# Transformer block: attention, retention, feed-forward, convolution and compressed attention

A Trainium2 kernel in Tile, and a series of changes to it. Each change is traced through the code, then its result is given.

The kernel takes one sequence of 512 rows and 1024 columns through a chain of unrolled jobs: attention with retention, a feed-forward part, a convolution part and a final compressed-attention part. TensorE multiplies operands that are split into a high and a low part and accumulates in PSUM; ScalarE and VectorE move results out, and GpSimd takes elementwise work and some DMAs. Generators in `bg` and `fill` and closures in `later` place secondary instructions between those of the main jobs. Tiles come from tagged pools with a fixed number of slots, and semaphores follow from the tracked accesses to each tile. The last job normalises the residual: `rsqrt` returns -8192 times the reciprocal root, and the factor `RS` = -1/8192 cancels that.

## The inputs

The reference program's inputs, by name, type and shape:

~~~text
x: float32 [1, 512, 1024]
norm1_g: float32 [1, 1024]
w_in: float32 [1, 1024, 12800]
q_norm_g: float32 [1, 12, 128]
k_norm_g: float32 [1, 12, 128]
ret_gn_g: float32 [1, 2048]
ret_gn_b: float32 [1, 2048]
w_proj_a: float32 [1, 512, 1024]
w_proj_b: float32 [1, 2048, 1024]
w_out: float32 [1, 1024, 1024]
norm2_g: float32 [1, 1024]
w_up: float32 [1, 1024, 4096]
w_down: float32 [1, 4096, 1024]
a_norm_2: float32 [1, 1024]
a_w_in_2: float32 [1, 1024, 8192]
a_conv_w_2: float32 [1, 3, 2048]
a_w_out_2: float32 [1, 2048, 1024]
kv_norm_2: float32 [1024]
w_kv_2: float32 [1024, 1536]
cmp_pos_k_2: float32 [32, 64]
cmp_w1_k_2: float32 [2048, 256]
cmp_w2_k_2: float32 [256, 64]
cmp_pos_v_2: float32 [32, 64]
cmp_w1_v_2: float32 [2048, 256]
cmp_w2_v_2: float32 [256, 64]
b_norm_2: float32 [1, 1024]
b_w_in_2: float32 [1, 1024, 2096]
b_w_out_2: float32 [1, 1024, 1024]
final_norm_2: float32 [1024]
~~~

## The kernel

This version passes the check below. Parts that the changes do not touch are left out, as marked.

~~~python
import math
from collections import deque
from contextlib import ExitStack
import numpy as np
import concourse.bass as bass
import concourse.tile as tile
from concourse import mybir
from concourse._compat import with_exitstack
from concourse.masks import make_identity
F32 = mybir.dt.float32
F32R = mybir.dt.float32r
BF16 = mybir.dt.bfloat16
I32 = mybir.dt.int32
AF = mybir.ActivationFunctionType
ALU = mybir.AluOpType
AX = mybir.AxisListType
PSUM = bass.MemoryType.PSUM
DRAM = bass.MemoryType.DRAM
S = 512
D = 1024
NEG = -1e30
EPS = 1e-6
RS = -1.0 / 8192
RATE = (3.2, 1.7, 1.7, 2.0)
import os
VEC = {}
# ... lines 27 to 31 left out
NVEC = sum(v[1] for v in VEC.values())
class Weights:
    def __init__(self, nc, pool, ahead=1, ahead_dma=2):
        self.nc, self.pool = nc, pool
        self.plan, self.raws, self.ready = [], deque(), deque()
        self.n_dma = self.n_split = self.n_out = 0
        self.ahead, self.ahead_dma = ahead, ahead_dma
        self.todo, self.lazy, self.sub = deque(), False, nc.vector
    def raws_in(self, pool, bufs):
        while self.raws:
            self._split()
        self.raw_pool, self.raw_bufs = pool, bufs
    def _dma(self):
# ... lines 45 to 49 left out
        for j in range(0, nk, kt):
            raw = self.raw_pool.tile([128, 1024], F32, tag="raw", name="raw", bufs=self.raw_bufs)
# ... lines 52 to 61 left out
    def _split(self):
# ... lines 63 to 66 left out
        for j, raw in parts:
            wh, wl = (
                self.pool.tile([128, 1024], F32R, tag=t, name=t, bufs=4)[:, :kt * n].rearrange("p (k c) -> p k c", k=kt)
# ... lines 70 to 88 left out
    def step(self, n=1):
        for _ in range(n):
            if self.todo:
                self.todo.popleft()()
    def get(self):
        self.n_out += 1
        self.step(len(self.todo))
        while self.n_dma < min(self.n_out + self.ahead_dma, len(self.plan)):
            self._dma()
        while self.n_split < min(self.n_out + self.ahead, len(self.plan)):
            self._split()
        return self.ready.popleft()
@with_exitstack
def block_kernel(ctx, tc, I, out):
    nc = tc.nc
    V, A, G, PE = nc.vector, nc.scalar, nc.gpsimd, nc.tensor
    P = 128
    cp = ctx.enter_context(tc.tile_pool(name="cp", bufs=1))
    wp = ctx.enter_context(tc.tile_pool(name="wp", bufs=4))
    st = ctx.enter_context(tc.tile_pool(name="st", bufs=4))
    dr = ctx.enter_context(tc.tile_pool(name="dr", bufs=1, space=DRAM))
    psg = ctx.enter_context(tc.tile_pool(name="psg", bufs=4, space=PSUM))
    psa = ctx.enter_context(tc.tile_pool(name="psa", bufs=1, space=PSUM))
    xin = I["x"][0].rearrange("(t p) d -> p t d", p=P)
    vec = cp.tile([P, NVEC], F32, name="vec")
    A.dma_start(out=vec, in_=I["vecs"])
    ident = cp.tile([P, P], F32, name="ident")
    make_identity(nc, ident)
    def vcol(name, a=None, b=None):
        o, n = VEC[name]
        return vec[:, o + (a or 0):o + (n if b is None else b)]
    ws = Weights(nc, wp)
    bg = deque()
    def tick(n=1):
        for _ in range(n):
            while bg:
                try:
                    next(bg[0])
                    break
                except StopIteration:
                    bg.popleft()
    def finish(gen):
        while gen in bg:
            tick()
    def rsqrt(dst, src, n, by=V):
        a = st.tile([P, 24], F32, tag="rs_a", name="rs_a")[:, :n]
        V.tensor_single_scalar(a.bitcast(I32), src.bitcast(I32), 1, op=ALU.logical_shift_right)
        V.tensor_scalar(dst.bitcast(I32), a.bitcast(I32), -1, 0x5F3759DF, op0=ALU.mult, op1=ALU.add)
        for c in (1.0, -2.0, 16.0):
            if n == 1:
                by.tensor_scalar(a, dst, src, dst, op0=ALU.mult, op1=ALU.mult)
            else:
                V.tensor_mul(a, dst, dst)
                V.tensor_mul(a, a, src)
            if n == 1:
                by.tensor_scalar(dst, a, -3.0 * c * c, dst, op0=ALU.add, op1=ALU.mult)
            else:
                V.scalar_tensor_tensor(dst, a, -3.0 * c * c, dst, op0=ALU.add, op1=ALU.mult)
    def split_T(dst_h, dst_l, t, src, gain=None):
        for b in range(2):
            ps = psa.tile([P, 4, P], F32, tag="tr", name="tr", bufs=2)
            for k in range(4):
                PE.transpose(ps[:, k], src[:, (4 * b + k) * P:(4 * b + k + 1) * P], ident)
            oh = dst_h[:, 4 * b:4 * b + 4, t * P:(t + 1) * P]
            ol = dst_l[:, 4 * b:4 * b + 4, t * P:(t + 1) * P]
            if gain is None:
                A.activation(oh, ps, AF.Copy)
                V.tensor_sub(ol, ps, oh.bitcast(F32))
            else:
                y = rp.tile([P, 4, P], F32, tag="gx", name="gx", bufs=2)
                g = vcol(gain, 4 * b, 4 * b + 4)
                V.tensor_tensor(y, ps, g[:, :, None].to_broadcast([P, 4, P]), op=ALU.mult)
                A.activation(oh, y, AF.Copy)
                V.tensor_sub(ol, y, oh.bitcast(F32))
    def norm(src, xs, scale=None, by=V):
        v = st.tile([P, 1], F32, tag="msq", name="msq")
        A.activation(xs, src, AF.Square, scale=1.0 if scale is None else scale, accum_out=v)
        V.tensor_scalar(v, v, 1.0 / D, EPS, op0=ALU.mult, op1=ALU.add)
        r = st.tile([P, 1], F32, tag="rstd", name="rstd")
        rsqrt(r, v, 1, by)
        if scale is not None:
            by.tensor_tensor(r, r, scale, op=ALU.mult)
        V.tensor_scalar(xs, src, r, RS, op0=ALU.mult, op1=ALU.mult)
    late = []
    def arrive(t, xs, gain=None):
        x = cur["x"]
        if t < 2:
            late.append(lambda: split_T(*x, t, xs, gain))
        else:
            split_T(*x, t, xs, gain)
    def mm3(ps, lh, ll, rh, rl, start, stop, check=True):
        PE.matmul(ps, lh, rh, start=start, stop=False, skip_group_check=not check)
        PE.matmul(ps, lh, rl, start=False, stop=False, skip_group_check=not check)
        PE.matmul(ps, ll, rh, start=False, stop=stop, skip_group_check=not check)
    def gemm7(op, evac):
        banks = {}
        for name, o, at_ in (("p1", "a11", "g0"), ("p7", "s3", "g1"), ("p4", "a22", "g1"), ("p5", "s1", "os"),
# ... lines 186 to 188 left out
            if new:
                banks[at_] = [psa.tile([P, 512], F32, tag=at_[i], name="g") if at_ == "os" else
                              psg.tile([P, 512], F32, tag="g", name="g") for i in range(2)]
# ... lines 192 to 198 left out
    def st_unit(w, k0, c0, sums):
        d = {f"w{a + 1}{b + 1}": (w, k0 + 512 * a, 4, [(c0 + 512 * b, 512)], None) for a in range(2) for b in range(2)}
        d.update({n: (sums[n], 0, 4, [(0, 512)], None) for n in sums})
        return [d[n] for n in ("w11", "t3", "t4", "t1", "t2", "w21", "w22")]
    def st_sums(w, k0, c0):
        q = {(a, b): w[k0 + 512 * a:k0 + 512 * a + 512, c0 + 512 * b:c0 + 512 * b + 512]
             for a in range(2) for b in range(2)}
        t = {n: dr.tile([512, 512], F32, name=f"{n}_{len(st_names)}") for n in ("t1", "t2", "t3", "t4")}
        st_names.append(0)
        def put(n, src):
            return lambda: G.dma_start(out=t[n], in_=src)
        def add(n, src):
            return lambda: G.dma_start(out=t[n], in_=src, accum_op=ALU.add)
        return t, [put("t1", q[0, 0]), put("t3", q[0, 1]), add("t1", q[0, 1]), add("t3", q[1, 1]),
                   put("t2", t["t1"]), add("t2", q[1, 1]), put("t4", t["t2"]), add("t4", q[1, 0])]
    def operands(make, hold, first, h, r0, r1, scratch):
        def put(name, src):
            if h == 0:
                hold[name] = [make(name, x) for x in "hl"]
            hi, lo = (x[:, 2 * h:2 * h + 2] for x in hold[name])
            A.activation(hi, src, AF.Copy)
            V.tensor_sub(lo, src, hi.bitcast(F32))
# ... lines 221 to 236 left out
        put("s4", s2)
    def acc7(u, first, last, done, before=False):
        res = cur["res"]
        lo, hi = slice(0, 512), slice(512, 1024)
        def add(dst, ps, op=ALU.add):
            V.tensor_tensor(dst, dst, ps, op=op)
        def add_u(i, u):
            add(res[:, 2 + i, hi], u, ALU.subtract)
            add(res[:, 2 + i, lo], u)
            add(res[:, i, hi], u, ALU.subtract)
# ... lines 247 to 270 left out
    def gemm(xs_mode, xk, nu, evac, pace=1, halves=None):
        banks = [psg.tile([P, 512], F32, tag="g", name="g") for _ in range(4)]
# ... lines 273 to 295 left out
    def job(units, fn):
        ws.plan.extend(units)
        jobs.append(fn)
    def U(w, k0, nk, cols, gain=None, per=4):
        return [(w, k0 + 128 * u, min(per, nk), cols, None if gain is None else vcol(gain, u, u + min(per, nk)))
                for u in range(0, nk, per)]
    xp = ctx.enter_context(tc.tile_pool(name="xp", bufs=1))
    def new_x():
        return (xp.tile([P, 8, S], F32R, tag="xh", name="xh"), xp.tile([P, 8, S], F32R, tag="xl", name="xl"))
    cur = {}
    def xk(k):
        return cur["x"][0][:, k], cur["x"][1][:, k]
    fa, fr = ExitStack(), ExitStack()
    rp = fr.enter_context(tc.tile_pool(name="rp", bufs=1))
    ws.raws_in(rp, 4)
    pa = fa.enter_context(tc.tile_pool(name="pa", bufs=1))
    def page(tag, bufs, dt=F32, shape=(P, 4, S)):
        return pa.tile(list(shape), dt, tag=tag, name=tag, bufs=bufs)
    w_in = I["w_in"][0]
    gq = cp.tile([P, 12], F32, name="gq")
    rg2 = cp.tile([P, 32], F32, name="rg2")
# ... lines 317 to 331 left out
    vdram = {g: dr.tile([S, 512], F32, name=f"vdram{g}") for g in (1, 2)}
    sdram = dr.tile([S, 16], F32, name="sdram")
    wdram = dr.tile([S, 8], F32, name="wdram")
    st12 = cp.tile([P, 4, 16], F32, name="st12")
    st0 = cp.tile([P, 4, 8], F32, name="st0")
    w12 = cp.tile([P, 4, 8], F32, name="w12")
    w0 = cp.tile([P, 4, 4], F32, name="w0")
    def qk_block(g, which, col):
        def run():
            raw = page("rk", 2)
            ssq = st.tile([P, 16], F32, tag="ssq", name="ssq")
            at[which, g] = (raw, ssq)
            def evac(t, ps):
                A.activation(raw[:, t], ps, AF.Copy)
                sq = pa.tile([P, 4, P], F32, tag="s2", name="sq", bufs=8)
                A.activation(sq, ps.rearrange("p (h d) -> p h d", h=4), AF.Square)
                V.tensor_reduce(ssq[:, 4 * t:4 * t + 4], sq, axis=AX.X, op=ALU.add)
            gemm(True, xk, 2, evac, 2)
        job(U(w_in, 0, 8, [(col + g * 512, 512)]), run)
    def v_block(g):
        def run():
# ... lines 353 to 355 left out
            def evac(t, ps):
                if g == 0:
                    A.activation(vp_[:, t], ps, AF.Copy)
                else:
                    tmp = pa.tile([P, 512], F32, tag="s2", name="vtmp", bufs=8)
                    A.activation(tmp, ps, AF.Copy)
                    G.dma_start(out=vd[t * P:(t + 1) * P, :], in_=tmp)
# ... lines 363 to 367 left out
    def s2(shape, name, dt=F32):
        return pa.tile(shape, dt, tag="s2", name=name, bufs=8)
    def attn(g):
        tab = pa.tile([P, 4, 256], F32, tag="tab", name="tab", bufs=1)
        n = 256 if g == 0 else 128
        nc.sync.dma_start(out=tab[:, :, :n], in_=I[f"c_alibi{g}"])
        T = {}
        for which in "kq":
            raw, ssq = at.pop((which, g))
            r = st.tile([P, 16], F32, tag="rk16", name="rk16")
# ... lines 378 to 384 left out
            for h in range(4):
                ps = psa.tile([P, 4, P], F32, tag="tr", name="tr", bufs=2)
# ... lines 387 to 401 left out
        for r in range(4):
# ... lines 403 to 411 left out
            for h0 in range(0, 4, hp):
                ps = psa.tile([P, hp, nk * P], F32, tag="s", name="s")
# ... lines 414 to 424 left out
            po = psa.tile([P, 512], F32, tag="o", name="o")
            for kb in range(nk):
                ps = psa.tile([P, 4, P], F32, tag="tr", name="tr", bufs=2)
                for h in range(4):
                    PE.transpose(ps[:, h], sb[h // hp][:, h % hp, kb * P:(kb + 1) * P], ident)
                pt = s2([P, 4, P], "pt")
                V.tensor_copy(pt, ps)
                for h in range(4):
                    PE.matmul(po[:, h * P:(h + 1) * P], pt[:, h], vv[:, k0 // P + kb, h * P:(h + 1) * P],
                              start=kb == 0 and h == 0, stop=kb == nk - 1 and h == 3, skip_group_check=True)
                yield
            A.activation(oo[:, r], po, AF.Copy)
        if g == 2:
            G.dma_start(out=sdram.rearrange("(a r) s -> a r s", r=4), in_=st12)
    def merge():
        sn = cp.tile([P, 4, 16], F32, name="sn")
        G.dma_start(out=sn, in_=sdram.rearrange("(t p) s -> p t s", p=P))
        wn = cp.tile([P, 4, 8], F32, name="wn")
        e = cp.tile([P, 3, 4, 4], F32, name="e3")
        f = cp.tile([P, 4, 4, 4], F32, name="f3")
# ... lines 445 to 460 left out
        G.dma_start(out=wdram.rearrange("(t p) s -> p t s", p=P), in_=wn)
        G.dma_start(out=w12, in_=wdram.rearrange("(a r) s -> a r s", r=4))
        yield
        o0, o1, o2 = (at.pop(("o", g)) for g in range(3))
        oa = page("v", 1)
        oah, oal = page("tk", 2, F32R), page("tk", 2, F32R)
        at["oa"] = (oah, oal)
        for r in range(4):
            a = o1[:, r].rearrange("p (h d) -> p h d", h=4)
            b = o2[:, r].rearrange("p (h d) -> p h d", h=4)
            V.tensor_tensor(a, a, w12[:, r, 0:4, None].to_broadcast([P, 4, P]), op=ALU.mult)
            G.tensor_tensor(b, b, w12[:, r, 4:8, None].to_broadcast([P, 4, P]), op=ALU.mult)
            V.tensor_tensor(a, a, b, op=ALU.add)
            ps = psa.tile([P, 4, P], F32, tag="tr", name="tr", bufs=2)
            for h in range(4):
                PE.transpose(ps[:, h], o1[:, r, h * P:(h + 1) * P], ident)
            A.activation(oa.rearrange("p h (a r) -> p r h a", r=4)[:, r], ps, AF.Copy)
            yield
        for i in range(4):
            a = o0[:, i].rearrange("p (h d) -> p h d", h=4)
            V.tensor_tensor(a, a, w0[:, i, :, None].to_broadcast([P, 4, P]), op=ALU.mult)
            ps = psa.tile([P, 4, P], F32, tag="tr", name="tr", bufs=2)
            for h in range(4):
                PE.transpose(ps[:, h], o0[:, i, h * P:(h + 1) * P], ident)
            sl = slice(i * P, (i + 1) * P)
            V.tensor_tensor(oa[:, :, sl], ps, oa[:, :, sl], op=ALU.add)
            A.activation(oah[:, :, sl], oa[:, :, sl], AF.Copy)
            V.tensor_sub(oal[:, :, sl], oa[:, :, sl], oah[:, :, sl].bitcast(F32))
            yield
    for g in (1, 2, 0):
        qk_block(g, "k", 1536)
        qk_block(g, "q", 0)
        v_block(g)
    def merge_start():
        at["gen"] = merge()
        bg.append(at["gen"])
    job([], merge_start)
    ya = {}
    def gate_a(cb):
        def run():
            y = page("y", 2)
            ya[cb] = y
            gemm(False, xk, 2, lambda i, ps: A.activation(y[:, i], ps, AF.Tanh, scale=0.5), 2)
        job(U(w_in, 0, 8, [(10752 + cb * 512, 512)]), run)
    def proj_a(cb):
        def run():
            finish(at["gen"])
            oah, oal = at["oa"]
            y = ya[cb]
            gemm(False, lambda k: (oah[:, k], oal[:, k]), 1,
                 lambda i, ps: V.scalar_tensor_tensor(y[:, i], y[:, i], 1.0, ps, op0=ALU.add, op1=ALU.mult))
        job(U(I["w_proj_a"][0], 0, 4, [(cb * 512, 512)]), run)
    sums = {}
# ... lines 514 to 519 left out
    def sum_some(n, after):
        if sum_steps:
            tiny = rp.tile([P, 64], F32, tag="tiny", name="tiny", bufs=1)
            guard = G.tensor_copy(tiny[:, 0:1], after[:, 0:1])
            with tc.issue_after(guard.ins):
                for _ in range(min(n, len(sum_steps))):
                    sum_steps.popleft()()
    bacc = rp.tile([P, 8, S], F32, tag="res", name="bacc")
    rt = {}
    def split2(hi, lo, ps):
        A.activation(hi, ps, AF.Copy)
        V.tensor_sub(lo, ps, hi.bitcast(F32))
    def ret_qk(h):
        def run():
            hi, lo = page("rk", 2, F32R), page("rk", 2, F32R)
            rt["qk", h] = (hi, lo)
            gemm(False, xk, 2, lambda i, ps: split2(hi[:, i], lo[:, i], ps))
            sum_some(4, hi[:, 0].bitcast(F32))
        job(U(w_in, 0, 8, [(4608 + h * 256, 256), (5632 + h * 256, 256)]), run)
    def ret_v(h):
        def run():
            hi, lo = page("tk", 2, F32R), page("tk", 2, F32R)
            rt["v", h] = (hi, lo)
            gemm(True, xk, 2, lambda i, ps: split2(hi[:, i], lo[:, i], ps))
            sum_some(4, hi[:, 0].bitcast(F32))
            rt["gen", h] = ret(h)
            bg.append(rt["gen", h])
        job(U(w_in, 0, 8, [(6656 + h * 512, 512)]), run)
    def ret(h):
        qh, ql = rt.pop(("qk", h))
        vh, vl = rt.pop(("v", h))
        dec = pa.tile([P, 4, 256], F32, tag="tab", name="dec", bufs=1).rearrange("p a b -> p (a b)")[:, :512]
# ... lines 552 to 554 left out
        for i in range(4):
            n = S - i * P
            ps = psa.tile([P, 512], F32, tag="s", name="s")[:, :n]
# ... lines 558 to 572 left out
        for t in range(4):
            ps = psa.tile([P, 512], F32, tag="os"[t % 2], name="o")
# ... lines 575 to 577 left out
            bs = st.tile([P, 6], F32, tag="bs", name="bs")
            mv = st.tile([P, 2], F32, tag="mv", name="mv")
            V.bn_stats(bs, ps)
            V.bn_aggr(mv, bs)
            rs = st.tile([P, 1], F32, tag="rs", name="rs")
# ... lines 583 to 596 left out
        for f in range(4):
            ps = psa.tile([P, 4, P], F32, tag="tr", name="tr", bufs=2)
# ... lines 599 to 609 left out
        def run():
            sg = page("o", 3)
            def evac(i, ps):
                A.activation(sg[:, i], ps, AF.Tanh, scale=0.5)
                V.scalar_tensor_tensor(sg[:, i], sg[:, i], 1.0, ps, op0=ALU.add, op1=ALU.mult)
            gemm(False, xk, 2, evac)
            rt["sg", h] = sg
            sum_some(4, sg[:, 0])
# ... lines 618 to 652 left out
            def evac(i, ps):
                t = s2([P, 512], "tb")
                A.activation(t, ps, AF.Tanh, scale=0.5)
                blend(1, i, t)
            gemm(False, xk, 2, evac)
        job(U(w_in, 0, 8, [(11776 + cb * 512, 512)]), run)
    def blend(cb, i, t):
        if i == 0:
            ya["hl", cb] = [page(*(("tk", 2), ("o", 3))[cb], F32R) for _ in range(2)]
        hi, lo = ya["hl", cb]
        V.scalar_tensor_tensor(t, t, 1.0, bacc[:, 4 * cb + i], op0=ALU.add, op1=ALU.mult)
        V.tensor_tensor(t, t, ya[cb][:, i], op=ALU.add)
        A.activation(hi[:, i], t, AF.Copy)
        V.tensor_sub(lo[:, i], t, hi[:, i].bitcast(F32))
# ... lines 667 to 669 left out
    def w_out(cb):
        def run():
            if cb == 0:
                cur["res"] = rp.tile([P, 4, D], F32, tag="res", name="res")
                for t in range(4):
                    nc.scalar.dma_start(out=cur["res"][:, t], in_=xin[:, t])
            def evac(t, ps):
                dst = cur["res"][:, t, cb * 512:(cb + 1) * 512]
                V.scalar_tensor_tensor(dst, ps, 0.5, dst, op0=ALU.mult, op1=ALU.add)
                if cb == 1:
                    if t == 0:
                        cur["x"] = new_x()
                    split_T(*cur["x"], t, cur["res"][:, t], "norm2")
            def yk(k):
                hi, lo = ya["hl", k // 4]
                return hi[:, k % 4], lo[:, k % 4]
# ... lines 686 to 691 left out
    def ffn_start():
        fa.close()
        ff["p"] = fb.enter_context(tc.tile_pool(name="pb", bufs=1))
        ff["u"] = fft("u", (P, 2, 512), "u", 1)
        r2 = ff["r2"] = st.tile([P, 4], F32, tag="r2", name="r2")
        for t in range(4):
            v = st.tile([P, 1], F32, tag="msq", name="msq")
# ... lines 699 to 702 left out
    def fft(name, shape, tag, bufs, dt=F32):
        return ff["p"].tile(list(shape), dt, tag=tag, name=name, bufs=bufs)
    job([], ffn_start)
    def operand_tile(pool, bufs):
        return lambda name, x: pool.tile([P, 4, 256], F32R, tag=name + x, name=name,
                                         bufs=bufs if name in ("a11", "s3") else 1)
    def scratch_tile(pool):
        return lambda: pool.tile([P, 2, 256], F32, tag="sT", name="sT", bufs=3)
# ... lines 711 to 728 left out
            def done(t):
                if t == 2:
                    cur["x"] = new_x()
                if t == 2:
                    ff["xs"] = fft("xs", (P, 2, D), "r0", 1)
                xs = ff["xs"][:, t - 2] if t > 1 else fft("xs", (P, D), "r1", 2)
                norm(cur["res"][:, t], xs, ff["r2"][:, t:t + 1], G)
                arrive(t, xs, "anorm")
                V.tensor_scalar(cur["res"][:, t], cur["res"][:, t], ff["r2"][:, t:t + 1], None, op0=ALU.mult)
# ... lines 738 to 748 left out
    hdram = dr.tile([S, D], F32, name="hdram")
    def conv_start():
        fb.close()
        cv["p"] = fc.enter_context(tc.tile_pool(name="pc", bufs=1))
        cv["u"] = cv["p"].tile([P, 2, 512], F32, name="u")
        cv["taps"] = cv["p"].tile([P, 64], F32, name="taps")
        V.tensor_scalar(cv["taps"][:, :48], vcol("conv"), 0.5, None, op0=ALU.mult)
    job([], conv_start)
    a_in, a_out = I["a_w_in_2"][0], I["a_w_out_2"][0]
    def conv_blocks(j):
        def c_run():
            cv["c", j] = cv["p"].tile([P, 4, S], F32, tag="c", name="c", bufs=3)
            gemm(False, xk, 2, lambda i, ps: A.activation(cv["c", j][:, i], ps, AF.Copy),
                 halves="last" if j == 0 else None)
        def u_run():
            c, taps = cv["c", j], cv["taps"]
            def evac(i, ps):
                vp_ = cv["p"].tile([P, S + 64], F32, tag="vp", name="vp", bufs=2)
# ... lines 767 to 774 left out
        def z_run():
            c = cv["c", j]
            def evac(i, ps):
                s = cv["p"].tile([P, S], F32, tag="s", name="s", bufs=2)
                A.activation(s, ps, AF.Tanh, scale=0.5)
                V.scalar_tensor_tensor(s, s, 1.0, ps, op0=ALU.add, op1=ALU.mult)
                G.tensor_mul(c[:, i], c[:, i], s)
            gemm(False, xk, 2, evac)
# ... lines 783 to 786 left out
            def evac(i, ps):
                V.tensor_mul(c[:, i], ps, c[:, i])
                if i % 2:
                    r0 = cv["c", j - j % 2][:, i - 1:i + 1]
                    operands(operand_tile(cv["p"], 1), cv["y", j // 2], j % 2 == 0, i // 2, r0, c[:, i - 1:i + 1],
                             scratch_tile(cv["p"]))
# ... lines 793 to 797 left out
    def conv_out(m):
        def run():
            def done(t):
                if t == 2:
                    cur["x"] = new_x()
                if t % 2 == 0:
                    cv["xs"] = cv["p"].tile([P, 2, D], F32, tag="c", name="xs", bufs=3)
                norm(cur["res"][:, t], cv["xs"][:, t % 2], None, G)
                arrive(t, cv["xs"][:, t % 2])
                nc.scalar.dma_start(out=hdram[t * P:(t + 1) * P, :], in_=cur["res"][:, t])
# ... lines 808 to 814 left out
    def nsa_start():
# ... lines 816 to 818 left out
        ws.raw_pool = n_["p"] = fd.enter_context(tc.tile_pool(name="pd", bufs=1))
        cm = n_["cmask"] = n_["p"].tile([P, 4, 32], F32, name="cmask")
        rp_ = n_["rope"] = n_["p"].tile([P, 4, 32], F32, name="rope")
        mk = n_["mask"] = n_["p"].tile([P, P], BF16, name="mask")
        ib = n_["ib"] = n_["p"].tile([P, P], BF16, name="ib")
# ... lines 824 to 830 left out
        n_["v"] = n_["p"].tile([P, 4, 2, 4, P], F32R, name="v")
        load_w1("k")
    def t8(name, shape, dt=F32):
        return n_["p"].tile(list(shape), dt, tag="t8", name=name, bufs=8)
    def t4(name, shape, dt=F32):
        return n_["p"].tile(list(shape), dt, tag="t4", name=name, bufs=3)
    def sm(name, shape, dt=F32):
        return n_["p"].tile(list(shape), dt, tag="p", name=name, bufs=8)
    def ms(name, shape, dt=F32):
        return n_["p"].tile(list(shape), dt, tag="ms", name=name, bufs=3)
    def load_w1(nm):
        n_["w1", nm] = []
        for o in range(2):
            w = t8("w1", (P, 8, 256))
            n_["w1", nm].append(w)
            nc.sync.dma_start(out=w, in_=I[f"cmp_w1_{nm}_2"][o * D:(o + 1) * D, :].rearrange("(i p) h -> p i h", p=P))
# ... lines 847 to 850 left out
        def evac(i, ps):
            src = ps.rearrange("p (m two) -> p two m", two=2)
            for e in range(2):
                for o in range(2):
                    dst = ev[64 * o:64 * o + 64, i // 2, 2 * (i % 2) + e]
                    (A.copy if o else V.tensor_copy)(dst, src[64 * e:64 * e + 64, o])
        gemm(False, xk, 2, evac, halves="last")
        bg.append(compress())
    def compress():
        ev = n_["ev"]
        kc = n_["kc"] = n_["p"].tile([P, 4, 2, 32], F32R, name="kc")
        vc = n_["vc"] = n_["p"].tile([P, 4, 2, P], F32, name="vc")
        V.memset(kc.bitcast(F32), 0.0)
        G.memset(vc, 0.0)
        for kv, nm in enumerate("kv"):
# ... lines 866 to 870 left out
            ph = psa.tile([P, 2, 124], F32, tag="o", name="ph")
# ... lines 872 to 890 left out
            if kv == 0:
                pk = psa.tile([P, 4, 31], F32, tag="o", name="pk")
# ... lines 893 to 897 left out
            else:
                pv = psa.tile([P, 4, 64], F32, tag="o", name="pv")
# ... lines 900 to 931 left out
    def gates_run():
        ps = psg.tile([P, 512], F32, tag="g", name="pgate")
        for u in range(2):
            w = ws.get()
            for k in range(4):
                xh_, xl_ = xk(4 * u + k)
                mm3(ps, w[k][0][:, :P], w[k][1][:, :P], xh_, xl_, u == 0 and k == 0, u == 1 and k == 3)
        gt = sm("gt", (48, S))
        A.activation(gt, ps[:48], AF.Tanh, scale=0.5)
        def rest():
            pt = psa.tile([P, 4, 48], F32, tag="tr", name="trg", bufs=2)
            for t in range(4):
                PE.transpose(pt[:, t], gt[:, t * P:(t + 1) * P], ident[:48, :48])
            gates = n_["gates"] = n_["p"].tile([P, 4, 48], F32, name="gates")
            V.tensor_scalar(gates, pt, 1.0, None, op0=ALU.add)
            yield
        bg.append(rest())
        bg.append(cmp_all(0))
    def gate3(t, h0, nh, b):
        return n_["gates"][:, t].rearrange("p (h b) -> p h b", b=3)[:, h0:h0 + nh, b]
    def q_split(dst, ps):
        for o in range(2):
            src = ps[64 * o:64 * o + 64]
            A.activation(dst[o][0:64], src, AF.Copy)
            V.tensor_sub(dst[o][64:128], src, dst[o][0:64].bitcast(F32))
    def q_run():
        n_["q", 0] = t8("q0", (P, 4, 512))
        gemm(True, xk, 2, lambda t, ps: A.activation(n_["q", 0][:, t], ps, AF.Copy, scale=0.125), 2)
    def qT(ps, g, pr, ts):
        for i, t in enumerate(ts):
            PE.transpose(ps[:, i], n_["q", g // 2][:, t, (2 * (g % 2) + pr) * P:(2 * (g % 2) + pr + 1) * P], ident)
    def cmp_all(cb):
        if cb == 0:
            n_["pct"] = t8("pct", (P, 4, 4, P))
        done = None
        for t in range(4):
            qu = []
            for gg in range(2):
                pq = psa.tile([P, 2, P], F32, tag="tr", name="trq", bufs=2)
                for pr in range(2):
                    qT(pq[:, pr:pr + 1], 2 * cb + gg, pr, [t])
                qu.append(ms("qu", (P, 4, P), F32R))
                q_split([qu[gg][:, o::2] for o in range(2)], pq)
            yield
            if done:
                done()
            ps = psg.tile([P, 8, 2, 32], F32, tag="g", name="sc")
            for gg in range(2):
                for h in range(4):
                    PE.matmul(ps[:, 4 * gg + h].rearrange("p j n -> p (j n)"), qu[gg][:, h],
                              n_["kc"][:, 2 * cb + gg].rearrange("p j n -> p (j n)"), start=True, stop=True)
            p = n_["p"].tile([P, 8, 32], F32, tag="pc", name="pc", bufs=1)
            m = st.tile([P, 8], F32, tag="cm", name="cm")
            d = st.tile([P, 8], F32, tag="cd", name="cd")
            V.tensor_tensor(p, ps[:, :, 1], n_["cmask"][:, t, None, :].to_broadcast([P, 8, 32]), op=ALU.add)
            V.tensor_tensor(p, ps[:, :, 0], p, op=ALU.add)
            V.tensor_reduce(m, p, axis=AX.X, op=ALU.max)
            V.tensor_scalar(m, m, -1e29, None, op0=ALU.max)
            V.tensor_tensor(p, p, m[:, :, None].to_broadcast([P, 8, 32]), op=ALU.subtract)
            A.activation(p, p, AF.Exp)
            yield
# ... lines 993 to 995 left out
            V.tensor_tensor(d, d, gate3(t, 8 * cb, 8, 0), op=ALU.mult)
            V.tensor_tensor(p, p, d[:, :, None].to_broadcast([P, 8, 32]), op=ALU.mult)
            rope(n_["q", cb][:, t].rearrange("p (h d) -> p h d", h=8), t, 8)
            def done(t=t, p=p):
                pt = psa.tile([P, 2, P], F32, tag="tr", name="trc", bufs=2)
                for gg in range(2):
                    PE.transpose(pt[:, gg], p[:, 4 * gg:4 * gg + 4].rearrange("p h n -> p (h n)"), ident)
                A.copy(n_["pct"][:, t, 2 * cb:2 * cb + 2], pt)
            yield
        done()
    def z_evac(sz, ps):
        A.activation(sz, ps, AF.Tanh, scale=0.5)
        V.scalar_tensor_tensor(sz, sz, 1.0, ps, op0=ALU.add, op1=ALU.mult)
    job(U(w_kv, 0, 8, [(0, 512)], "kvnorm"), kc_run)
# ... lines 1010 to 1013 left out
    def q_fill():
        n_["q", 1] = t8("q1", (P, 4, 512))
        for b in range(2):
            w = ws.get()
            for t in range(4):
                ps = psg.tile([P, 256], F32, tag="g", name="pq")
# ... lines 1020 to 1027 left out
    def z_fill(*bs):
        for b in bs:
            n_["sz", b] = t4("sz", (P, 2, S))
            w = ws.get()
            for f in range(2):
                ps = psg.tile([P, 512], F32, tag="g", name="pz")
                for k in range(8):
                    xh_, xl_ = xk(k)
                    sl = slice(f * P, (f + 1) * P)
                    mm3(ps, w[k][0][:, sl], w[k][1][:, sl], xh_, xl_, k == 0, k == 7)
                    if k < 7:
                        yield
                z_evac(n_["sz", b][:, f], ps)
                yield
    def bo_tile(t, cb, w, kk):
        while any((k // 2, t) not in ydone for k in kk):
            yield
        ps = psg.tile([P, 512], F32, tag="g", name="pbo")
        for i, (k, (wh_, wl_)) in enumerate(zip(kk, w)):
            y = n_["y", k // 2][:, :, k % 2, t * P:(t + 1) * P]
            mm3(ps, y[:, 0], y[:, 1], wh_, wl_, i == 0, i == len(kk) - 1)
            if i < len(kk) - 1:
                yield
        dst = cur["res"][:, t, cb * 512:(cb + 1) * 512]
        V.scalar_tensor_tensor(dst, ps, 0.25, dst, op0=ALU.mult, op1=ALU.add)
        yield
    def bo_fill():
        for cb in range(2):
            w = ws.get()
            for t in (3, 2, 1, 0):
                yield from bo_tile(t, cb, w, range(4))
    ydone = set()
    def bo_last():
# ... lines 1061 to 1064 left out
        w6 = [ws.get() for _ in range(2)]
        fg = t8("fg", (P, D))
        nc.scalar.dma_start(out=fg, in_=I["final_norm_2"].partition_broadcast(P))
        yield
        G.tensor_scalar(fg, fg, RS, None, op0=ALU.mult)
        for t in (3, 2, 1, 0):
            o = t4("o", (P, D))
            src = cur["res"][:, t]
            v = st.tile([P, 2], F32, tag="fsq", name="fsq")
            for cb in range(2):
                w, kk = (w4[cb] + w6[cb], range(4, 8)) if t > 1 else (w6[cb], range(6, 8))
                yield from bo_tile(t, cb, w, kk)
                half = slice(cb * 512, cb * 512 + 512)
                A.activation(o[:, half], src[:, half], AF.Square, accum_out=v[:, cb:cb + 1])
            yield
            V.tensor_tensor(v[:, 0:1], v[:, 0:1], v[:, 1:2], op=ALU.add)
            V.tensor_scalar(v[:, 0:1], v[:, 0:1], 1.0 / D, EPS, op0=ALU.mult, op1=ALU.add)
            r = st.tile([P, 1], F32, tag="rstd", name="rstd")
            rsqrt(r, v[:, 0:1], 1)
            for cb in range(2):
                half = slice(cb * 512, cb * 512 + 512)
                if t > 1:
                    A.activation(o[:, half], src[:, half], AF.Copy, scale=r)
                    G.tensor_tensor(o[:, half], o[:, half], fg[:, half], op=ALU.mult)
                else:
                    V.scalar_tensor_tensor(o[:, half], src[:, half], r, fg[:, half], op0=ALU.mult, op1=ALU.mult)
                nc.sync.dma_start(out=out[0, t * P:(t + 1) * P, half], in_=o[:, half])
    def k_build(g, s):
        if s == 0:
            n_["kh"] = t8("kh", (P, 2, 2, S), F32R)
        kh = n_["kh"]
        k2 = ms("k2", (P, 4, 2, 64))
        G.tensor_copy(k2, n_["kr"][:, :, s, None, g * 64:(g + 1) * 64].to_broadcast([P, 4, 2, 64]))
        ps = psa.tile([P, 4, P], F32, tag="tr", name="trk", bufs=2)
        for t in range(4):
            PE.transpose(ps[:, t], k2[:, t].rearrange("p a b -> p (a b)"), ident)
        ps = ps.rearrange("p t c -> p (t c)")
        A.activation(kh[:, 0, s], ps, AF.Copy)
        V.tensor_sub(kh[:, 1, s], ps, kh[:, 0, s].bitcast(F32))
    def q_build(g, pr):
        if pr == 0:
            n_["qs"] = t8("qs", (P, 4, S), F32R)
        qs = n_["qs"]
        ps = psa.tile([P, 4, P], F32, tag="tr", name="trq", bufs=2)
        qT(ps, g, pr, range(4))
        q_split([qs[:, 2 * pr + o] for o in range(2)], ps.rearrange("p t c -> p (t c)"))
    units = [(g, t, s) for g in range(4) for t in (3, 2, 1, 0) for s in range(2)]
    at_ = {"live": 0}
    later = deque()
    def width(t):
        return 4 >> (0, 1, 2, 2)[t]
    def s_stream():
        for i, (g, t, s) in enumerate(units):
            if t == 3 and s == 0:
                if g == 2:
                    while bg:
# ... lines 1121 to 1129 left out
            m = st.tile([P, 4], F32, tag="am", name="am")
            d = st.tile([P, 4], F32, tag="ad", name="ad")
            pp = at_[i] = []
            for h0 in range(0, 4, hp):
                yield 1
                ps = psg.tile([P, hp, n], F32, tag="g", name="ps")
                p = sm("p", (P, hp, n))
                for h in range(hp):
                    PE.matmul(ps[:, h, t * P:], n_["ib"], n_["mask"], start=h == 0, stop=False, skip_group_check=True)
                    for j in range(2):
                        PE.matmul(ps[:, h], qs[:, h0 + h, t * P:(t + 1) * P], kh[:, j, s, :n], start=False,
                                  stop=j == 1, skip_group_check=True)
                V.tensor_reduce(m[:, h0:h0 + hp], ps, axis=AX.X, op=ALU.max, negate=True)
                for h in range(hp):
                    A.activation(p[:, h], ps[:, h], AF.Exp, bias=m[:, h0 + h:h0 + h + 1],
                                 accum_out=d[:, h0 + h:h0 + h + 1])
                    pp.append(p[:, h])
            def scale(i=i, pp=pp, d=d, g=g, t=t, s=s, n=n):
                at_["scaled"] = i
                V.reciprocal(d, d)
                V.tensor_tensor(d, d, gate3(t, 4 * g, 4, 1 + s), op=ALU.mult)
                for h in range(4):
                    if h == 1:
                        A.activation(pp[h], pp[h], AF.Copy, scale=d[:, h:h + 1])
                    else:
                        G.tensor_tensor(pp[h], pp[h], d[:, h:h + 1].to_broadcast([P, n]), op=ALU.mult)
            later.append(scale)
    steps = [(i, kb) for i, (g, t, s) in enumerate(units) for kb in range(t + 1)]
    def pT(j):
        i, kb = steps[j]
        g, t, s = units[i]
        assert at_["scaled"] >= i
        pp = at_[i]
        tr = psa.tile([P, 4, P], F32, tag="tr", name="trp", bufs=2)
        for h in range(4):
            PE.transpose(tr[:, 2 * (h % 2) + h // 2], pp[h][:, kb * P:(kb + 1) * P], ident)
        ph = n_["p"].tile([P, 4, P], F32R, tag="ph", name="ph", bufs=2)
        pl = n_["p"].tile([P, 4, P], F32R, tag="pl", name="pl", bufs=2)
        A.activation(ph, tr, AF.Copy)
        if kb == t:
            at_["live"] -= 4 // width(t)
        return ph, pl, tr
    def pv(j, ph, pl):
        i, kb = steps[j]
        g, t, s = units[i]
        v = n_["v"]
        if s == 0 and kb == 0:
            n_["po"] = psa.tile([P, 2, 2, P], F32, tag="so"[t % 2], name="po")
        po = n_["po"]
        for c, x in enumerate((ph, pl)):
            PE.matmul(po.rearrange("p a b c -> p (a b c)"), v[:, kb, s, g], x.rearrange("p a b -> p (a b)"),
                      start=s == 0 and kb == 0 and c == 0, stop=s == 1 and kb == t and c == 1, skip_group_check=True)
        if s == 0 and kb == 0:
            for pr in range(2):
                for o in range(2):
                    PE.matmul(po[64 * o:64 * o + 64, o, pr], n_["vc"][:, g, pr, 64 * o:64 * o + 64],
                              n_["pct"][:, t, g], start=False, stop=False, skip_group_check=True)
        if s == 1 and kb == t:
            later.append(lambda: y_1(g, t, po))
    def y_1(g, t, po):
        sl = slice(t * P, (t + 1) * P)
        yh, yl = n_["y", g][:, 0, :, sl], n_["y", g][:, 1, :, sl]
        y = ms("y", (P, 2, P))
        for o in range(2):
# ... lines 1194 to 1200 left out
            def y_3():
                V.tensor_sub(yl, y, yh.bitcast(F32))
                ydone.add((g, t))
            later.append(y_3)
        later.append(y_2)
    def nsa_attn():
# ... lines 1207 to 1212 left out
        def s_next(n):
            for _ in range(n):
                if want[0] is None or at_["live"] + want[0] > 8:
                    return
                at_["live"] += want[0]
                want[0] = next(ss, None)
        def more(n=1):
            for _ in range(n):
                while fill:
                    try:
                        next(fill[0])
                        break
                    except StopIteration:
                        fill.popleft()
        def deferred():
            for _ in range(len(later)):
                later.popleft()()
        def enter(g):
            while fill:
                more()
            if g == 0:
                fill.append(z_fill(0, 1))
                fill.append(q_fill())
            if g == 1:
                bg.append(cmp_all(1))
                fill.append(z_fill(2, 3))
            if g == 2:
                n_["x2"] = new_x()
                r = cur["res"] = n_["x2"][1].bitcast(F32).rearrange("p k s -> p (k s)").rearrange(
                    "p (t d) -> p t d", t=4)
                for t in range(4):
                    nc.scalar.dma_start(out=r[:, t], in_=hdram[t * P:(t + 1) * P, :])
                fill.append(bo_fill())
            if g == 3:
                fill.append(bo_last())
            if g < 2:
                n_["y", g] = t8("y", (P, 2, 2, S), F32R)
            else:
                n_["y", g] = n_["x2"][0][:, 4 * (g - 2):4 * (g - 1)].rearrange("p (a b) c -> p a b c", a=2)
# ... lines 1252 to 1257 left out
        for j in range(len(steps)):
            if nxt is None:
                nxt = pT(j)
                V.tensor_sub(nxt[1], nxt[2], nxt[0].bitcast(F32))
            cur_ = nxt
            nxt = None
            g = units[steps[j][0]][0]
            if g != g0:
                enter(g)
                g0 = g
            if j + 1 < len(steps):
                nxt = pT(j + 1)
            s_next(2)
# ... lines 1271 to 1278 left out
            pv(j, cur_[0], cur_[1])
        while later:
            deferred()
        while fill:
# ... lines 1283 to 1297 left out
def _constants():
    f = np.float32
    sl = (2.0 ** (-8.0 * np.arange(1, 13, dtype=f) / 12)).astype(f)
    c = {}
    q = np.arange(128)[:, None]
# ... lines 1303 to 1328 left out
_INS = [
# ... lines 1330 to 1332 left out
def _cols(a):
    return np.ascontiguousarray(a).reshape(-1, 128).T
# ... lines 1335 to 1343 left out
def build(nc, arrays):
    I = {n: nc.dram_tensor(f"in_{n}", a.shape, mybir.dt.from_np(a.dtype), kind="ExternalInput").ap()
         for n, a in arrays.items()}
    out = nc.dram_tensor("out_0", (1, S, D), F32, kind="ExternalOutput").ap()
    with tile.TileContext(nc) as tc:
        block_kernel(tc, I, out)
def kernel(**inputs):
    import concourse.bacc as bacc
    from concourse.bass_utils import run_bass_kernel_spmd
    nc = bacc.Bacc("TRN2", target_bir_lowering=False, num_devices=1)
    arrays = _arrays(inputs)
    build(nc, arrays)
    r = run_bass_kernel_spmd(nc, [{f"in_{n}": a for n, a in arrays.items()}], core_ids=[0])
    return r.results[0]["out_0"]
~~~

## The check

Each version is built for the chip and then run in the instruction-level simulator with its race detector on. The run must end, and the outputs must be finite and agree with the reference within bounds. A version can fail by a data race (a PSUM bank conflict among them), a semaphore race, a deadlock, NaN or inf, wrong values, a read of memory that it has not written, or a refusal by the build. The simulator fills memory that was never written with NaN and refuses most reads of bytes that still belong to an earlier tile. Tile gives a tile its slot at its first write; tiles of one tag take their slots in the order in which the code first writes them, while other ready work may be reordered; a deadlock over slots is found when the kernel is built.

## Change 1, to the kernel above

~~~diff
--- before.py
+++ after.py
@@ -1083,12 +1083,11 @@
             rsqrt(r, v[:, 0:1], 1)
             for cb in range(2):
                 half = slice(cb * 512, cb * 512 + 512)
-                if t > 1:
-                    A.activation(o[:, half], src[:, half], AF.Copy, scale=r)
-                    G.tensor_tensor(o[:, half], o[:, half], fg[:, half], op=ALU.mult)
+                if t == 0 and cb:
+                    V.tensor_scalar(o[:, half], o[:, half], r, None, op0=ALU.mult)
                 else:
-                    V.scalar_tensor_tensor(o[:, half], src[:, half], r, fg[:, half], op0=ALU.mult, op1=ALU.mult)
-                nc.sync.dma_start(out=out[0, t * P:(t + 1) * P, half], in_=o[:, half])
+                    A.activation(o[:, half], o[:, half], AF.Copy, scale=r)
+                (nc.sync if t or cb else nc.scalar).dma_start(out=out[0, t * P:(t + 1) * P, half], in_=o[:, half])
     def k_build(g, s):
         if s == 0:
             n_["kh"] = t8("kh", (P, 2, 2, S), F32R)
~~~

The final normalisation now scales `o[:, half]` in place by `r` instead of forming it from `src`, `r` and `fg`, and one store moves to the `nc.scalar` queue. Two things are to be checked: whether `o[:, half]` holds `src` times `fg` when `r` is applied to it, and whether every `dma_start` to `out` reads `o[:, half]` only after its last write.

Ahead of the final loop one instruction writes `o`: `A.activation(o[:, half], src[:, half], AF.Square, accum_out=v[:, cb:cb + 1])`. Each half of `o` therefore holds `src` squared. `fg` is loaded from `final_norm_2` and multiplied by `RS`, but the diff removes both lines that applied it to the output.

The new lines read only `o[:, half]` and `r`, so they form `src` squared times `r`. In `rsqrt` an update with constant c leaves -2·c³ times the Newton value: -2, then 16, then -8192 for c = 1, -2, 16. `RS` = -1/8192, carried by `fg`, was the factor that cancelled this. `o` does not hold `src` times `fg`: the square, the sign, the factor 8192 and the missing weight all reach the result, for every `t`.

Each `dma_start` follows the single scaling of its half in the same iteration and reads the tile just written, on either queue, so the tracked access orders the store. The finished bytes are stored, and all 512 rows of them are wrong.

Verdict: it gives wrong values.

Result: the version gave wrong values.

~~~text
output 0 (1, 512, 1024): relative error 2.438e+08 (under 2e-2 is asked for); farthest at (0, 292, 123): -738780184576.0 for 828.534423828125
~~~

## Change 2, to the kernel above

~~~diff
--- before.py
+++ after.py
@@ -136,7 +136,10 @@
         V.tensor_scalar(dst.bitcast(I32), a.bitcast(I32), -1, 0x5F3759DF, op0=ALU.mult, op1=ALU.add)
         for c in (1.0, -2.0, 16.0):
             if n == 1:
-                by.tensor_scalar(a, dst, src, dst, op0=ALU.mult, op1=ALU.mult)
+                if by is V:
+                    V.scalar_tensor_tensor(a, dst, src, dst, op0=ALU.mult, op1=ALU.mult)
+                else:
+                    by.tensor_scalar(a, dst, src, dst, op0=ALU.mult, op1=ALU.mult)
             else:
                 V.tensor_mul(a, dst, dst)
                 V.tensor_mul(a, a, src)
@@ -1075,20 +1078,21 @@
                 w, kk = (w4[cb] + w6[cb], range(4, 8)) if t > 1 else (w6[cb], range(6, 8))
                 yield from bo_tile(t, cb, w, kk)
                 half = slice(cb * 512, cb * 512 + 512)
-                A.activation(o[:, half], src[:, half], AF.Square, accum_out=v[:, cb:cb + 1])
-            yield
-            V.tensor_tensor(v[:, 0:1], v[:, 0:1], v[:, 1:2], op=ALU.add)
-            V.tensor_scalar(v[:, 0:1], v[:, 0:1], 1.0 / D, EPS, op0=ALU.mult, op1=ALU.add)
+                A.activation(sm("sq", (P, 512)), src[:, half], AF.Square, accum_out=v[:, cb:cb + 1])
+                G.tensor_tensor(o[:, half], src[:, half], fg[:, half], op=ALU.mult)
+                if cb == 0:
+                    V.tensor_scalar(v[:, 0:1], v[:, 0:1], 1.0 / D, EPS, op0=ALU.mult, op1=ALU.add)
+            yield
+            V.scalar_tensor_tensor(v[:, 0:1], v[:, 1:2], 1.0 / D, v[:, 0:1], op0=ALU.mult, op1=ALU.add)
             r = st.tile([P, 1], F32, tag="rstd", name="rstd")
             rsqrt(r, v[:, 0:1], 1)
             for cb in range(2):
                 half = slice(cb * 512, cb * 512 + 512)
-                if t > 1:
-                    A.activation(o[:, half], src[:, half], AF.Copy, scale=r)
-                    G.tensor_tensor(o[:, half], o[:, half], fg[:, half], op=ALU.mult)
+                if t == 0 and cb:
+                    V.tensor_scalar(o[:, half], o[:, half], r, None, op0=ALU.mult)
                 else:
-                    V.scalar_tensor_tensor(o[:, half], src[:, half], r, fg[:, half], op0=ALU.mult, op1=ALU.mult)
-                nc.sync.dma_start(out=out[0, t * P:(t + 1) * P, half], in_=o[:, half])
+                    A.activation(o[:, half], o[:, half], AF.Copy, scale=r)
+                (nc.sync if t or cb else nc.scalar).dma_start(out=out[0, t * P:(t + 1) * P, half], in_=o[:, half])
     def k_build(g, s):
         if s == 0:
             n_["kh"] = t8("kh", (P, 2, 2, S), F32R)
~~~

The last block sends its squares to an `sm("sq")` tile, fills `o` with `src` times `fg` on GpSimd, scales it in place, and forms `v` and part of `rsqrt` with `scalar_tensor_tensor`. Two things are to be checked: whether the tag `"p"` slots suffice for `sq` beside the tiles counted by `at_["live"]`, and whether `v[:, 0:1]` holds the full mean square plus one `EPS`.

Tag `"p"` has 8 slots, and `s_next` stops when `at_["live"]` would pass 8, so `sq` can arrive as a ninth tile. Its 512 floats are no larger than the `(48, S)` tile of the same tag. `sq` has one writer and no reader, so its slot is free once the Square is done. If all slots are taken, `sq` waits for the oldest `p`, which is released by its `scale` and by the transposes in `pT`. Those need gates and the slots of `tr`, `ph`, `pl` and `po`; none of them is fed by `sq`, `v` or `o`. The `scale` and the transposes may come later in the code, but ready work may be reordered ahead of the waiting Square, so the wait runs one way and no circle closes.

`accum_out` puts the half sums s0 and s1 into columns 0 and 1 of `v`. At `cb == 0` column 0 becomes s0/D + `EPS`. The later `scalar_tensor_tensor` adds s1/D, giving (s0 + s1)/D + `EPS`, with one `EPS`. In `rsqrt`, the new form for `V` computes (`dst`·`src`)·`dst`, the same product as `tensor_scalar`.

`o` becomes `src`·`fg` on GpSimd and is scaled by `r` once on either branch; `RS` inside `fg` cancels -8192.

Verdict: it passes the check.

Result: the version passed the check.

## Change 3, on top of change 2

~~~diff
--- before.py
+++ after.py
@@ -468,17 +468,6 @@
         oa = page("v", 1)
         oah, oal = page("tk", 2, F32R), page("tk", 2, F32R)
         at["oa"] = (oah, oal)
-        for r in range(4):
-            a = o1[:, r].rearrange("p (h d) -> p h d", h=4)
-            b = o2[:, r].rearrange("p (h d) -> p h d", h=4)
-            V.tensor_tensor(a, a, w12[:, r, 0:4, None].to_broadcast([P, 4, P]), op=ALU.mult)
-            G.tensor_tensor(b, b, w12[:, r, 4:8, None].to_broadcast([P, 4, P]), op=ALU.mult)
-            V.tensor_tensor(a, a, b, op=ALU.add)
-            ps = psa.tile([P, 4, P], F32, tag="tr", name="tr", bufs=2)
-            for h in range(4):
-                PE.transpose(ps[:, h], o1[:, r, h * P:(h + 1) * P], ident)
-            A.activation(oa.rearrange("p h (a r) -> p r h a", r=4)[:, r], ps, AF.Copy)
-            yield
         for i in range(4):
             a = o0[:, i].rearrange("p (h d) -> p h d", h=4)
             V.tensor_tensor(a, a, w0[:, i, :, None].to_broadcast([P, 4, P]), op=ALU.mult)
~~~

The loop in `merge` that weights `o1` and `o2`, adds them and writes their transposes into `oa` is removed. Two things are to be checked: whether every element of `oa` is written before `V.tensor_tensor(oa[:, :, sl], ps, oa[:, :, sl], op=ALU.add)` reads it, and whether `oah` and `oal` still carry the weighted contributions of all three groups.

`oa = page("v", 1)` takes a tile from a tag with one slot, and a tile receives its slot at its first write. With the loop over `r` gone, the line `A.activation(oa.rearrange("p h (a r) -> p r h a", r=4)[:, r], ps, AF.Copy)` is gone too. It was the only line that wrote `oa` without reading it.

The first instruction that touches `oa` is now `V.tensor_tensor(oa[:, :, sl], ps, oa[:, :, sl], op=ALU.add)` at `i` = 0. It reads 128 columns of all four heads as its second input, and nothing has written them. The bytes of that single slot do not belong to `oa`'s data when the read comes, so the simulator refuses it. The slices for `i` = 1, 2, 3 have the same gap.

`o1` and `o2` are still popped from `at`, but nothing multiplies them by `w12` or transposes them. `oah` and `oal` would lack two of the three groups. That second fault would show only in the output values; the read stops the run earlier. A chip would add leftover bytes, so harm is not confined to the simulator.

Verdict: it reads memory that it has not written, or goes out of bounds.

Result: the version read memory that it had not written, or went out of bounds.

~~~text
RuntimeError: Attempt to read data for sbuf tensor v_2446 (id: 290) accessed memory that's potentially conflicting with
  - v_1799 (line 316, id: 225)
~~~

## Change 4, on top of change 2

This one passes the check and is taken as given; some later changes start from it.

~~~diff
--- before.py
+++ after.py
@@ -468,27 +468,31 @@
         oa = page("v", 1)
         oah, oal = page("tk", 2, F32R), page("tk", 2, F32R)
         at["oa"] = (oah, oal)
-        for r in range(4):
-            a = o1[:, r].rearrange("p (h d) -> p h d", h=4)
-            b = o2[:, r].rearrange("p (h d) -> p h d", h=4)
-            V.tensor_tensor(a, a, w12[:, r, 0:4, None].to_broadcast([P, 4, P]), op=ALU.mult)
-            G.tensor_tensor(b, b, w12[:, r, 4:8, None].to_broadcast([P, 4, P]), op=ALU.mult)
-            V.tensor_tensor(a, a, b, op=ALU.add)
-            ps = psa.tile([P, 4, P], F32, tag="tr", name="tr", bufs=2)
-            for h in range(4):
-                PE.transpose(ps[:, h], o1[:, r, h * P:(h + 1) * P], ident)
-            A.activation(oa.rearrange("p h (a r) -> p r h a", r=4)[:, r], ps, AF.Copy)
-            yield
         for i in range(4):
             a = o0[:, i].rearrange("p (h d) -> p h d", h=4)
             V.tensor_tensor(a, a, w0[:, i, :, None].to_broadcast([P, 4, P]), op=ALU.mult)
             ps = psa.tile([P, 4, P], F32, tag="tr", name="tr", bufs=2)
             for h in range(4):
                 PE.transpose(ps[:, h], o0[:, i, h * P:(h + 1) * P], ident)
-            sl = slice(i * P, (i + 1) * P)
-            V.tensor_tensor(oa[:, :, sl], ps, oa[:, :, sl], op=ALU.add)
-            A.activation(oah[:, :, sl], oa[:, :, sl], AF.Copy)
-            V.tensor_sub(oal[:, :, sl], oa[:, :, sl], oah[:, :, sl].bitcast(F32))
+            A.activation(oa[:, :, i * P:(i + 1) * P], ps, AF.Copy)
+            yield
+        for r in range(4):
+            a = o1[:, r].rearrange("p (h d) -> p h d", h=4)
+            V.tensor_tensor(a, a, w12[:, r, 0:4, None].to_broadcast([P, 4, P]), op=ALU.mult)
+            for h in range(4):
+                b = o2[:, r, h * P:(h + 1) * P]
+                A.activation(b, b, AF.Copy, scale=w12[:, r, 4 + h:5 + h])
+            V.tensor_tensor(o1[:, r], o1[:, r], o2[:, r], op=ALU.add)
+            yield
+            ps = psa.tile([P, 4, P], F32, tag="tr", name="tr", bufs=2)
+            for h in range(4):
+                PE.transpose(ps[:, h], o1[:, r, h * P:(h + 1) * P], ident)
+            own = oa.rearrange("p h (a r) -> p r h a", r=4)[:, r]
+            V.tensor_tensor(own, ps, own, op=ALU.add)
+            yield
+        for h in range(4):
+            A.activation(oah[:, h], oa[:, h], AF.Copy)
+            V.tensor_sub(oal[:, h], oa[:, h], oah[:, h].bitcast(F32))
             yield
     for g in (1, 2, 0):
         qk_block(g, "k", 1536)
@@ -977,6 +981,7 @@
                 q_split([qu[gg][:, o::2] for o in range(2)], pq)
             yield
             if done:
+                yield
                 done()
             ps = psg.tile([P, 8, 2, 32], F32, tag="g", name="sc")
             for gg in range(2):
~~~

## Change 5, on top of change 2

~~~diff
--- before.py
+++ after.py
@@ -143,7 +143,7 @@
             else:
                 V.tensor_mul(a, dst, dst)
                 V.tensor_mul(a, a, src)
-            if n == 1:
+            if by is not V:
                 by.tensor_scalar(dst, a, -3.0 * c * c, dst, op0=ALU.add, op1=ALU.mult)
             else:
                 V.scalar_tensor_tensor(dst, a, -3.0 * c * c, dst, op0=ALU.add, op1=ALU.mult)
~~~

The second update in the loop of `rsqrt` now chooses its instruction by `by is not V` instead of `n == 1`. Two things are to be checked: whether every call with `by` other than `V` passes `dst` as a one-column operand, and whether `V.scalar_tensor_tensor`, with `dst` as both input and output, gives the same update as `by.tensor_scalar` for `n == 1`.

`rsqrt(dst, src, n, by=V)` receives another engine through `norm`, whose printed calls pass `G`. `norm` builds `r` as a `[P, 1]` tile and calls `rsqrt(r, v, 1, by)`. With `by` = `G`, `n` is therefore 1, and `by.tensor_scalar` keeps a one-column `dst` as its per-partition scalar. The call in `bo_last` leaves `by` at `V`. For `n` above 1 with `V`, the condition selects `V.scalar_tensor_tensor`, exactly the instruction that the old test chose. Among the printed calls, only `n == 1` on `V` changes.

For that case the old form computes (`a` + -3c²)·`dst` with `dst` as a scalar operand. The new form takes `a` as first input, -3c² as immediate, `ALU.add`, then multiplies by `dst` as second tensor: (`a` + -3c²)·`dst` again. The Trainium skill's page "VectorE: DVE Perf Modes" gives fp32 as that engine's compute format and lists a `[P, 1]` operand as read per partition, so both forms see the same numbers.

Input and output coincide on one element per partition, so no element is overwritten before it is needed. The factors -2, 16 and -8192 for c = 1, -2, 16 stay as they were.

Verdict: it passes the check.

Result: the version passed the check.

## Change 6, on top of change 4

~~~diff
--- before.py
+++ after.py
@@ -136,14 +136,11 @@
         V.tensor_scalar(dst.bitcast(I32), a.bitcast(I32), -1, 0x5F3759DF, op0=ALU.mult, op1=ALU.add)
         for c in (1.0, -2.0, 16.0):
             if n == 1:
-                if by is V:
-                    V.scalar_tensor_tensor(a, dst, src, dst, op0=ALU.mult, op1=ALU.mult)
-                else:
-                    by.tensor_scalar(a, dst, src, dst, op0=ALU.mult, op1=ALU.mult)
+                by.tensor_scalar(a, dst, src, dst, op0=ALU.mult, op1=ALU.mult)
             else:
                 V.tensor_mul(a, dst, dst)
                 V.tensor_mul(a, a, src)
-            if n == 1:
+            if by is not V:
                 by.tensor_scalar(dst, a, -3.0 * c * c, dst, op0=ALU.add, op1=ALU.mult)
             else:
                 V.scalar_tensor_tensor(dst, a, -3.0 * c * c, dst, op0=ALU.add, op1=ALU.mult)
@@ -1118,7 +1115,7 @@
         qT(ps, g, pr, range(4))
         q_split([qs[:, 2 * pr + o] for o in range(2)], ps.rearrange("p t c -> p (t c)"))
     units = [(g, t, s) for g in range(4) for t in (3, 2, 1, 0) for s in range(2)]
-    at_ = {"live": 0}
+    at_, scales = {"live": 0, "j": -3}, {}
     later = deque()
     def width(t):
         return 4 >> (0, 1, 2, 2)[t]
@@ -1153,7 +1150,10 @@
                     A.activation(p[:, h], ps[:, h], AF.Exp, bias=m[:, h0 + h:h0 + h + 1],
                                  accum_out=d[:, h0 + h:h0 + h + 1])
                     pp.append(p[:, h])
-            def scale(i=i, pp=pp, d=d, g=g, t=t, s=s, n=n):
+            def scale(i=i, pp=pp, d=d, g=g, t=t, s=s, n=n, put_off=True):
+                if put_off and at_["j"] + 2 < len(steps) and steps[at_["j"] + 2][0] < i:
+                    later.append(lambda me=scales[i]: me(put_off=False))
+                    return
                 at_["scaled"] = i
                 V.reciprocal(d, d)
                 V.tensor_tensor(d, d, gate3(t, 4 * g, 4, 1 + s), op=ALU.mult)
@@ -1162,6 +1162,7 @@
                         A.activation(pp[h], pp[h], AF.Copy, scale=d[:, h:h + 1])
                     else:
                         G.tensor_tensor(pp[h], pp[h], d[:, h:h + 1].to_broadcast([P, n]), op=ALU.mult)
+            scales[i] = scale
             later.append(scale)
     steps = [(i, kb) for i, (g, t, s) in enumerate(units) for kb in range(t + 1)]
     def pT(j):
@@ -1270,6 +1271,7 @@
                 V.tensor_sub(nxt[1], nxt[2], nxt[0].bitcast(F32))
             cur_ = nxt
             nxt = None
+            at_["j"] = j
             g = units[steps[j][0]][0]
             if g != g0:
                 enter(g)
~~~

`rsqrt` selects its instructions differently, and `scale` may put itself off by one round of `later`, calling the function stored in `scales[i]`. Two things are to be checked: whether a postponed call scales the `pp` and `d` of its own unit exactly once, and whether `at_["scaled"]` has reached `i` before `pT` transposes that unit's tiles.

`scales[i] = scale` is executed before `later.append(scale)`, so the entry exists when `scale` first runs. The postponing branch appends `lambda me=scales[i]: me(put_off=False)`: `me` is bound at that moment, and `i`, `pp` and `d` are defaults of the stored function. That branch returns before any instruction. The second call has `put_off=False` and cannot postpone again, so each unit gets one `V.reciprocal(d, d)` and one scaling of its four `pp`.

In step j the loop sets `at_["j"]`, calls `pT(j + 1)` and `s_next(2)`; no printed line ahead of these runs `later`. Postponing requires `steps[j + 2][0] < i`, so `pT(j + 2)`, which precedes the next step's round, belongs to an earlier unit. Unit `i` can first be transposed by `pT(j + 3)`, after the postponed call. FIFO order keeps `at_["scaled"]` rising, since a condition true for `i` is true for `i + 1`. At the initial -3 the index is -1, the last unit, 31, which is below no `i`, so nothing is put off.

In `rsqrt`, both forms on `V` give (`a` - 3c²)·`dst`, and `G` keeps `tensor_scalar`.

Verdict: it passes the check.

Result: the version passed the check.

## Change 7, on top of change 4

~~~diff
--- before.py
+++ after.py
@@ -143,7 +143,7 @@
             else:
                 V.tensor_mul(a, dst, dst)
                 V.tensor_mul(a, a, src)
-            if n == 1:
+            if by is not V:
                 by.tensor_scalar(dst, a, -3.0 * c * c, dst, op0=ALU.add, op1=ALU.mult)
             else:
                 V.scalar_tensor_tensor(dst, a, -3.0 * c * c, dst, op0=ALU.add, op1=ALU.mult)
@@ -1093,11 +1093,12 @@
             rsqrt(r, v[:, 0:1], 1)
             for cb in range(2):
                 half = slice(cb * 512, cb * 512 + 512)
-                if t == 0 and cb:
-                    V.tensor_scalar(o[:, half], o[:, half], r, None, op0=ALU.mult)
+                if t > 1:
+                    A.activation(o[:, half], src[:, half], AF.Copy, scale=r)
+                    G.tensor_tensor(o[:, half], o[:, half], fg[:, half], op=ALU.mult)
                 else:
-                    A.activation(o[:, half], o[:, half], AF.Copy, scale=r)
-                (nc.sync if t or cb else nc.scalar).dma_start(out=out[0, t * P:(t + 1) * P, half], in_=o[:, half])
+                    V.scalar_tensor_tensor(o[:, half], src[:, half], r, fg[:, half], op0=ALU.mult, op1=ALU.mult)
+                nc.sync.dma_start(out=out[0, t * P:(t + 1) * P, half], in_=o[:, half])
     def k_build(g, s):
         if s == 0:
             n_["kh"] = t8("kh", (P, 2, 2, S), F32R)
@@ -1118,7 +1119,7 @@
         qT(ps, g, pr, range(4))
         q_split([qs[:, 2 * pr + o] for o in range(2)], ps.rearrange("p t c -> p (t c)"))
     units = [(g, t, s) for g in range(4) for t in (3, 2, 1, 0) for s in range(2)]
-    at_ = {"live": 0}
+    at_, scales = {"live": 0, "j": -3}, {}
     later = deque()
     def width(t):
         return 4 >> (0, 1, 2, 2)[t]
@@ -1153,7 +1154,10 @@
                     A.activation(p[:, h], ps[:, h], AF.Exp, bias=m[:, h0 + h:h0 + h + 1],
                                  accum_out=d[:, h0 + h:h0 + h + 1])
                     pp.append(p[:, h])
-            def scale(i=i, pp=pp, d=d, g=g, t=t, s=s, n=n):
+            def scale(i=i, pp=pp, d=d, g=g, t=t, s=s, n=n, put_off=True):
+                if put_off and at_["j"] + 2 < len(steps) and steps[at_["j"] + 2][0] < i:
+                    later.append(lambda me=scales[i]: me(put_off=False))
+                    return
                 at_["scaled"] = i
                 V.reciprocal(d, d)
                 V.tensor_tensor(d, d, gate3(t, 4 * g, 4, 1 + s), op=ALU.mult)
@@ -1162,6 +1166,7 @@
                         A.activation(pp[h], pp[h], AF.Copy, scale=d[:, h:h + 1])
                     else:
                         G.tensor_tensor(pp[h], pp[h], d[:, h:h + 1].to_broadcast([P, n]), op=ALU.mult)
+            scales[i] = scale
             later.append(scale)
     steps = [(i, kb) for i, (g, t, s) in enumerate(units) for kb in range(t + 1)]
     def pT(j):
@@ -1270,6 +1275,7 @@
                 V.tensor_sub(nxt[1], nxt[2], nxt[0].bitcast(F32))
             cur_ = nxt
             nxt = None
+            at_["j"] = j
             g = units[steps[j][0]][0]
             if g != g0:
                 enter(g)
~~~

The final normalisation again forms `o` from `src`, `r` and `fg`, `rsqrt` selects one instruction by `by`, and `scale` may postpone itself through `scales[i]`. Two things are to be checked: whether the earlier product in `o[:, half]` is wholly overwritten so that `fg` enters once, and whether each postponed `scale` runs for its own unit before `pT` reads that unit.

`G.tensor_tensor(o[:, half], src[:, half], fg[:, half], op=ALU.mult)` still fills both halves of `o`. For `t > 1`, `A.activation(o[:, half], src[:, half], AF.Copy, scale=r)` then writes the same 512 columns, taking its input from `src`; one GpSimd multiply by `fg` follows. For `t` of 1 and 0, `V.scalar_tensor_tensor` writes the whole half from `src`, `r` and `fg`. No instruction reads the earlier product, and the tracked write-after-write on `o` puts it first. `fg`, and with it `RS`, enters once against the -8192 in `r`.

A postponed `scale` appends a lambda whose default `me` is taken from `scales[i]` at once, so a later `def scale` in `s_stream` cannot redirect it. It carries its own `i`, `pp` and `d`, and with `put_off=False` it runs to the end. It was put off in step j only because step j + 2 belongs to a smaller unit. `pT(j + 2)` in the following step therefore does not touch unit `i`; the round behind it scales the unit, and `pT(j + 3)` meets `at_["scaled"]` >= `i`.

In `rsqrt`, the second update on `V` remains (`a` - 3c²)·`dst`.

Verdict: it passes the check.

Result: the version passed the check.

## Change 8, on top of change 4

~~~diff
--- before.py
+++ after.py
@@ -143,7 +143,7 @@
             else:
                 V.tensor_mul(a, dst, dst)
                 V.tensor_mul(a, a, src)
-            if n == 1:
+            if by is not V:
                 by.tensor_scalar(dst, a, -3.0 * c * c, dst, op0=ALU.add, op1=ALU.mult)
             else:
                 V.scalar_tensor_tensor(dst, a, -3.0 * c * c, dst, op0=ALU.add, op1=ALU.mult)
@@ -1118,7 +1118,7 @@
         qT(ps, g, pr, range(4))
         q_split([qs[:, 2 * pr + o] for o in range(2)], ps.rearrange("p t c -> p (t c)"))
     units = [(g, t, s) for g in range(4) for t in (3, 2, 1, 0) for s in range(2)]
-    at_ = {"live": 0}
+    at_ = {"live": 0, "j": -3}
     later = deque()
     def width(t):
         return 4 >> (0, 1, 2, 2)[t]
@@ -1153,7 +1153,10 @@
                     A.activation(p[:, h], ps[:, h], AF.Exp, bias=m[:, h0 + h:h0 + h + 1],
                                  accum_out=d[:, h0 + h:h0 + h + 1])
                     pp.append(p[:, h])
-            def scale(i=i, pp=pp, d=d, g=g, t=t, s=s, n=n):
+            def scale(i=i, pp=pp, d=d, g=g, t=t, s=s, n=n, put_off=True):
+                if put_off and at_["j"] + 2 < len(steps) and steps[at_["j"] + 2][0] < i:
+                    later.append(lambda: scale(put_off=False))
+                    return
                 at_["scaled"] = i
                 V.reciprocal(d, d)
                 V.tensor_tensor(d, d, gate3(t, 4 * g, 4, 1 + s), op=ALU.mult)
@@ -1270,6 +1273,7 @@
                 V.tensor_sub(nxt[1], nxt[2], nxt[0].bitcast(F32))
             cur_ = nxt
             nxt = None
+            at_["j"] = j
             g = units[steps[j][0]][0]
             if g != g0:
                 enter(g)
~~~

`rsqrt` selects its second instruction by `by`, and `scale` may put itself off by appending `lambda: scale(put_off=False)` to `later`. Two things are to be checked: whether the name `scale` in that lambda still denotes the same unit's function when the lambda runs, and whether `at_["scaled"]` has reached `i` before `pT` transposes that unit's tiles.

`lambda: scale(put_off=False)` looks `scale` up when it is called, and the one generator `s_stream` rebinds that name with each unit's `def scale`. `deferred` runs only the entries present at the start of a round, so the lambda waits for the next step, behind another `s_next(2)`.

Group 0's units 0 to 5 write 4, 4, 4, 4, 2, 2 tiles and take 4, 4, 3, 3, 2, 2 steps. In step 9, `pT(10)` lowers `at_["live"]` from 8 to 4 and `s_next(2)` completes unit 4. `steps[11][0]` is 3, so its `scale` is put off. In step 10, `s_next(2)` completes unit 5 and rebinds `scale`; the lambda of unit 4 now scales unit 5. Unit 5's own entry is put off, since `steps[12][0]` is 3, and scales unit 5 again in step 11.

The first pass leaves gate/sum in `d`, the `ad` tile; the second `V.reciprocal(d, d)` inverts that. `gates` is tanh plus 1, so a tanh saturated at -1 gives 0, an infinite reciprocal and NaN after the multiply. `at_["scaled"]` is already 5, so the assert lets unit 4 through `pT(14)` unscaled.

Verdict: it produces NaN or inf.

Result: the version produced NaN or inf.

~~~text
NonfiniteError: ad_13784 has 245 nonfinite elements, 47.8515625%
~~~
